# TensorE side of the up-projection of the convolution FFN: the four column passes emitted as straight-line code instead of a first pass plus a runtime loop

A Trainium2 kernel in raw Bass, reviewed for correctness before it was run.

## The reference

~~~python
import math
import jax
import jax.numpy as jnp
from jax import lax
import numpy as np
D_MODEL = 2048
BATCH = 1
SEQ = 256
DEPTH = 2
HEAD_DIM = 128
N_SLOTS = D_MODEL // HEAD_DIM
N_EVEN = (DEPTH + 1) // 2
N_ODD = DEPTH // 2
NSA_HEADS = 8
NSA_GROUPS = 2
NSA_HPG = NSA_HEADS // NSA_GROUPS
CMP_BLOCK = 32
CMP_STRIDE = 16
CMP_HIDDEN = 256
SEL_BLOCK = 64
SEL_TOP_N = 16
WINDOW = 512
MLA_HEADS = 8
MLA_Q_RANK = 512
MLA_KV_RANK = 256
MLA_NOPE = 128
MLA_ROPE = 64
MLA_V = 128
DSA_HEADS = 16
DSA_KV_HEADS = 4
IDX_HEADS = 16
IDX_DIM = 64
IDX_ROPE = 32
DSA_TOPK_MAX = 256
REL_BUCKETS = 32
REL_MAX_DIST = 128
FFN_HIDDEN = 4096
CONV_WIDTH = 3
ROPE_THETA = 10000.0
EPS = 1e-6
Q_BLOCK = 128
NEG = -1e30
FORCE = 1e9
EVEN_COLS = NSA_HEADS * HEAD_DIM + 6 * NSA_GROUPS * HEAD_DIM + 3 * NSA_HEADS + MLA_Q_RANK + MLA_KV_RANK + MLA_ROPE
EVEN_OUT = NSA_HEADS * HEAD_DIM + MLA_HEADS * MLA_V
ODD_COLS = DSA_HEADS * HEAD_DIM + 2 * DSA_KV_HEADS * HEAD_DIM + IDX_HEADS * IDX_DIM + IDX_DIM + IDX_HEADS
ODD_OUT = DSA_HEADS * HEAD_DIM
kernel_name = "hybrid_nsa_mla_dsa_convffn"
def _offsets(sizes):
    return [int(v) for v in np.cumsum(sizes)[:-1]]
def rms_norm(x, g):
    xf = x.astype(jnp.float32)
    y = xf * lax.rsqrt(jnp.mean(xf * xf, axis=-1, keepdims=True) + EPS)
    return (y * g.astype(jnp.float32)).astype(x.dtype)
def masked_softmax(logits, mask):
    lf = jnp.where(mask, logits.astype(jnp.float32), NEG)
    p = jax.nn.softmax(lf, axis=-1)
    return p * jnp.any(mask, axis=-1, keepdims=True)
def t5_bucket(dist):
    n = jnp.maximum(dist, 0)
    max_exact = REL_BUCKETS // 2
    nf = jnp.maximum(n, 1).astype(jnp.float32)
    large = max_exact + (jnp.log(nf / max_exact) / math.log(REL_MAX_DIST / max_exact)
                         * (REL_BUCKETS - max_exact)).astype(jnp.int32)
    large = jnp.minimum(large, REL_BUCKETS - 1)
    return jnp.where(n < max_exact, n, large)
def rope_tables(seq_len, dim):
    half = dim // 2
    inv = ROPE_THETA ** (-jnp.arange(half, dtype=jnp.float32) / half)
    ang = jnp.arange(seq_len, dtype=jnp.float32)[:, None] * inv[None, :]
    return jnp.cos(ang), jnp.sin(ang)
def apply_rope(x, cos, sin):
    half = x.shape[-1] // 2
    x1 = x[..., :half].astype(jnp.float32)
    x2 = x[..., half:].astype(jnp.float32)
    return jnp.concatenate([x1 * cos - x2 * sin, x1 * sin + x2 * cos], axis=-1).astype(x.dtype)
def ada_modulate(c, w, b):
    m = jax.nn.silu(c) @ w + b
    shift, scale, gate = jnp.split(m, 3, axis=-1)
    return shift[:, None], scale[:, None], gate[:, None]
def compress(x, pe, w1, b1, w2, b2):
    B_, S_, G_, d = x.shape
    ch = x.reshape(B_, S_ // CMP_STRIDE, CMP_STRIDE, G_, d)
    blk = jnp.concatenate([ch[:, :-1], ch[:, 1:]], axis=2) + pe[None, None, :, None, :]
    nc = blk.shape[1]
    flat = jnp.moveaxis(blk, 3, 2).reshape(B_, nc, G_, CMP_BLOCK * d)
    return jax.nn.gelu(flat @ w1 + b1) @ w2 + b2
def nsa_attention(q, k_cmp, v_cmp, k_slc, v_slc, k_win, v_win, gates, tbl):
    B_, S_, H_, d = q.shape
    G_, hpg = NSA_GROUPS, NSA_HPG
    nc = k_cmp.shape[1]
    ns = S_ // SEL_BLOCK
    n_sel = min(SEL_TOP_N, ns)
    nk_sel = n_sel * SEL_BLOCK
    scale = d ** -0.5
    cmp_start = jnp.arange(nc) * CMP_STRIDE
    cmp_end = cmp_start + CMP_BLOCK - 1
    blk_ids = jnp.arange(ns)
    sel_start = blk_ids * SEL_BLOCK
    overlap = jnp.clip(jnp.minimum(cmp_start[:, None] + CMP_BLOCK, sel_start[None, :] + SEL_BLOCK)
                       - jnp.maximum(cmp_start[:, None], sel_start[None, :]), 0, None
                       ).astype(jnp.float32) / CMP_BLOCK
    ks_blocks = k_slc.reshape(B_, ns, SEL_BLOCK, G_, d).transpose(0, 3, 1, 2, 4)
    vs_blocks = v_slc.reshape(B_, ns, SEL_BLOCK, G_, d).transpose(0, 3, 1, 2, 4)
    kw_pad = jnp.pad(k_win, ((0, 0), (WINDOW, 0), (0, 0), (0, 0)))
    vw_pad = jnp.pad(v_win, ((0, 0), (WINDOW, 0), (0, 0), (0, 0)))
    tbl_heads = tbl.reshape(REL_BUCKETS, G_, hpg)
    tbl_g = tbl_heads.transpose(1, 0, 2)
    b_ix = jnp.arange(B_)[:, None, None, None]
    g_ix = jnp.arange(G_)[None, :, None, None]
    off_blk = jnp.arange(SEL_BLOCK)
    off_win = jnp.arange(Q_BLOCK + WINDOW)
    def block(bi):
        q0 = bi * Q_BLOCK
        t = q0 + jnp.arange(Q_BLOCK)
        qb = lax.dynamic_slice_in_dim(q, q0, Q_BLOCK, axis=1).reshape(B_, Q_BLOCK, G_, hpg, d)
        gb = jax.nn.sigmoid(lax.dynamic_slice_in_dim(gates, q0, Q_BLOCK, axis=1).astype(jnp.float32)
                            ).reshape(B_, Q_BLOCK, G_, hpg, 3)
        dist_c = t[:, None] - cmp_end[None, :]
        bias_c = tbl_heads[t5_bucket(dist_c)].transpose(2, 3, 0, 1)
        s_c = jnp.einsum('bqghd,bkgd->bghqk', qb, k_cmp) * scale + bias_c
        p_c = masked_softmax(s_c, dist_c >= 0)
        o_c = jnp.einsum('bghqk,bkgd->bqghd', p_c.astype(v_cmp.dtype), v_cmp)
        imp = jnp.einsum('bghqk,kn->bgqn', p_c, overlap)
        tb = t // SEL_BLOCK
        forced = (blk_ids[None, :] == 0) | (blk_ids[None, :] == tb[:, None]) | (blk_ids[None, :] == tb[:, None] - 1)
        causal_blk = sel_start[None, :] <= t[:, None]
        score = jnp.where(forced, FORCE, jnp.where(causal_blk, imp, NEG))
        _, idx = lax.top_k(score, n_sel)
        k_g = ks_blocks[b_ix, g_ix, idx].reshape(B_, G_, Q_BLOCK, nk_sel, d)
        v_g = vs_blocks[b_ix, g_ix, idx].reshape(B_, G_, Q_BLOCK, nk_sel, d)
        pos_s = (idx[..., None] * SEL_BLOCK + off_blk).reshape(B_, G_, Q_BLOCK, nk_sel)
        dist_s = t[None, None, :, None] - pos_s
        bias_s = jnp.moveaxis(tbl_g[g_ix, t5_bucket(dist_s)], -1, 2)
        s_s = jnp.einsum('bqghd,bgqkd->bghqk', qb, k_g) * scale + bias_s
        p_s = masked_softmax(s_s, (dist_s >= 0)[:, :, None])
        o_s = jnp.einsum('bghqk,bgqkd->bqghd', p_s.astype(v_g.dtype), v_g)
        kw = lax.dynamic_slice_in_dim(kw_pad, q0, Q_BLOCK + WINDOW, axis=1)
        vw = lax.dynamic_slice_in_dim(vw_pad, q0, Q_BLOCK + WINDOW, axis=1)
        pos_w = q0 - WINDOW + off_win
        dist_w = t[:, None] - pos_w[None, :]
        mask_w = (pos_w[None, :] >= 0) & (dist_w >= 0) & (dist_w < WINDOW)
        bias_w = tbl_heads[t5_bucket(dist_w)].transpose(2, 3, 0, 1)
        s_w = jnp.einsum('bqghd,bkgd->bghqk', qb, kw) * scale + bias_w
        p_w = masked_softmax(s_w, mask_w)
        o_w = jnp.einsum('bghqk,bkgd->bqghd', p_w.astype(vw.dtype), vw)
        o = gb[..., 0:1] * o_c + gb[..., 1:2] * o_s + gb[..., 2:3] * o_w
        return o.reshape(B_, Q_BLOCK, H_ * d).astype(q.dtype)
    out = lax.map(block, jnp.arange(S_ // Q_BLOCK))
    return out.transpose(1, 0, 2, 3).reshape(B_, S_, H_ * d)
def mla_attention(q_nope, q_pe, k_nope, k_pe, v):
    B_, S_, H_, _ = q_nope.shape
    dv = v.shape[-1]
    scale = (MLA_NOPE + MLA_ROPE) ** -0.5
    kpos = jnp.arange(S_)
    def block(bi):
        q0 = bi * Q_BLOCK
        t = q0 + jnp.arange(Q_BLOCK)
        qn = lax.dynamic_slice_in_dim(q_nope, q0, Q_BLOCK, axis=1)
        qr = lax.dynamic_slice_in_dim(q_pe, q0, Q_BLOCK, axis=1)
        s = (jnp.einsum('bqhd,bkhd->bhqk', qn, k_nope) + jnp.einsum('bqhd,bkd->bhqk', qr, k_pe)) * scale
        p = masked_softmax(s, kpos[None, :] <= t[:, None])
        o = jnp.einsum('bhqk,bkhd->bqhd', p.astype(v.dtype), v)
        return o.reshape(B_, Q_BLOCK, H_ * dv)
    out = lax.map(block, jnp.arange(S_ // Q_BLOCK))
    return out.transpose(1, 0, 2, 3).reshape(B_, S_, H_ * dv)
def dsa_attention(q, k, v, iq, ik, iw, tbl):
    B_, S_, H_, d = q.shape
    kvh = k.shape[2]
    hpg = H_ // kvh
    k_sel = min(DSA_TOPK_MAX, S_ // 4)
    scale = d ** -0.5
    kpos = jnp.arange(S_)
    b_ix = jnp.arange(B_)[:, None, None]
    def block(bi):
        q0 = bi * Q_BLOCK
        t = q0 + jnp.arange(Q_BLOCK)
        iqb = lax.dynamic_slice_in_dim(iq, q0, Q_BLOCK, axis=1)
        iwb = lax.dynamic_slice_in_dim(iw, q0, Q_BLOCK, axis=1).astype(jnp.float32)
        rel = jax.nn.relu(jnp.einsum('bqhd,bkd->bqhk', iqb, ik).astype(jnp.float32))
        score = jnp.einsum('bqhk,bqh->bqk', rel, iwb)
        score = jnp.where(kpos[None, None, :] <= t[None, :, None], score, NEG)
        _, idx = lax.top_k(score, k_sel)
        kg = k[b_ix, idx]
        vg = v[b_ix, idx]
        dist = t[None, :, None] - idx
        bias = tbl[t5_bucket(dist)].reshape(B_, Q_BLOCK, k_sel, kvh, hpg).transpose(0, 3, 4, 1, 2)
        qb = lax.dynamic_slice_in_dim(q, q0, Q_BLOCK, axis=1).reshape(B_, Q_BLOCK, kvh, hpg, d)
        s = jnp.einsum('bqghd,bqkgd->bghqk', qb, kg) * scale + bias
        p = masked_softmax(s, (dist >= 0)[:, None, None])
        o = jnp.einsum('bghqk,bqkgd->bqghd', p.astype(vg.dtype), vg)
        return o.reshape(B_, Q_BLOCK, H_ * d)
    out = lax.map(block, jnp.arange(S_ // Q_BLOCK))
    return out.transpose(1, 0, 2, 3).reshape(B_, S_, H_ * d)
def even_mixer(h, rel_bias, w_in, w_out, nsa_qk_g, cmp_pe, cmp_w1, cmp_b1, cmp_w2, cmp_b2,
               mla_q_norm_g, mla_kv_norm_g, mla_w_uq, mla_w_ukv, mla_nope_g, mla_rope_g):
    B_, S_, _ = h.shape
    proj = h @ w_in
    sizes = (NSA_HEADS * HEAD_DIM, 6 * NSA_GROUPS * HEAD_DIM, 3 * NSA_HEADS, MLA_Q_RANK, MLA_KV_RANK, MLA_ROPE)
    q_n, kv_n, gate_n, cq, ckv, kpe = jnp.split(proj, _offsets(sizes), axis=-1)
    q_n = rms_norm(q_n.reshape(B_, S_, NSA_HEADS, HEAD_DIM), nsa_qk_g[0])
    kv_n = kv_n.reshape(B_, S_, 6, NSA_GROUPS, HEAD_DIM)
    k_cmp = rms_norm(compress(kv_n[:, :, 0], cmp_pe[0], cmp_w1[0], cmp_b1[0], cmp_w2[0], cmp_b2[0]), nsa_qk_g[1])
    v_cmp = compress(kv_n[:, :, 1], cmp_pe[1], cmp_w1[1], cmp_b1[1], cmp_w2[1], cmp_b2[1])
    k_slc = rms_norm(kv_n[:, :, 2], nsa_qk_g[1])
    k_win = rms_norm(kv_n[:, :, 4], nsa_qk_g[1])
    gates = gate_n.reshape(B_, S_, NSA_HEADS, 3)
    o_nsa = nsa_attention(q_n, k_cmp, v_cmp, k_slc, kv_n[:, :, 3], k_win, kv_n[:, :, 5], gates,
                          rel_bias[:, :NSA_HEADS])
    qf = (rms_norm(cq, mla_q_norm_g) @ mla_w_uq).reshape(B_, S_, MLA_HEADS, MLA_NOPE + MLA_ROPE)
    kvf = (rms_norm(ckv, mla_kv_norm_g) @ mla_w_ukv).reshape(B_, S_, MLA_HEADS, MLA_NOPE + MLA_V)
    cos, sin = rope_tables(S_, MLA_ROPE)
    q_nope = rms_norm(qf[..., :MLA_NOPE], mla_nope_g[0])
    q_pe = apply_rope(rms_norm(qf[..., MLA_NOPE:], mla_rope_g[0]), cos[:, None], sin[:, None])
    k_nope = rms_norm(kvf[..., :MLA_NOPE], mla_nope_g[1])
    k_pe = apply_rope(rms_norm(kpe, mla_rope_g[1]), cos, sin)
    o_mla = mla_attention(q_nope, q_pe, k_nope, k_pe, kvf[..., MLA_NOPE:])
    return jnp.concatenate([o_nsa, o_mla], axis=-1) @ w_out
def odd_mixer(h, rel_bias, w_in, w_out, qk_g):
    B_, S_, _ = h.shape
    proj = h @ w_in
    sizes = (DSA_HEADS * HEAD_DIM, DSA_KV_HEADS * HEAD_DIM, DSA_KV_HEADS * HEAD_DIM, IDX_HEADS * IDX_DIM, IDX_DIM, IDX_HEADS)
    q, k, v, iq, ik, iw = jnp.split(proj, _offsets(sizes), axis=-1)
    q = rms_norm(q.reshape(B_, S_, DSA_HEADS, HEAD_DIM), qk_g[0])
    k = rms_norm(k.reshape(B_, S_, DSA_KV_HEADS, HEAD_DIM), qk_g[1])
    v = v.reshape(B_, S_, DSA_KV_HEADS, HEAD_DIM)
    cos, sin = rope_tables(S_, IDX_ROPE)
    iq = iq.reshape(B_, S_, IDX_HEADS, IDX_DIM)
    iq = jnp.concatenate([apply_rope(iq[..., :IDX_ROPE], cos[:, None], sin[:, None]), iq[..., IDX_ROPE:]], axis=-1) * (IDX_DIM ** -0.5)
    ik = jnp.concatenate([apply_rope(ik[..., :IDX_ROPE], cos, sin), ik[..., IDX_ROPE:]], axis=-1)
    iw = iw * (IDX_HEADS ** -0.5)
    return dsa_attention(q, k, v, iq, ik, iw, rel_bias) @ w_out
def conv_ffn(h, w_up, conv_w, conv_b, w_down):
    S_ = h.shape[1]
    u = h @ w_up
    up = jnp.pad(u, ((0, 0), (CONV_WIDTH - 1, 0), (0, 0)))
    u = sum(conv_w[j] * up[:, j:j + S_] for j in range(CONV_WIDTH)) + conv_b
    gate, val = jnp.split(u, 2, axis=-1)
    return (jax.nn.silu(gate) * val) @ w_down
def setup_inputs(seed: int = 0) -> dict:
    key = jax.random.key(seed)
    ks = jax.random.split(key, 32)
    def w(k, shape, fan_in, mult=1.0):
        return jax.random.normal(k, shape, jnp.float32) * (mult * fan_in ** -0.5)
    def gain(k, shape):
        return 1.0 + 0.05 * jax.random.normal(k, shape, jnp.float32)
    def bias(k, shape, s=0.02):
        return s * jax.random.normal(k, shape, jnp.float32)
    D = D_MODEL
    return {
        "x": jax.random.normal(ks[0], (BATCH, SEQ, D), jnp.float32),
        "c": jax.random.normal(ks[1], (BATCH, D), jnp.float32),
        "rel_bias": bias(ks[2], (REL_BUCKETS, N_SLOTS), 0.5),
        "ada_w": w(ks[3], (DEPTH, 2, D, 3 * D), D, 0.5),
        "ada_b": bias(ks[4], (DEPTH, 2, 3 * D)),
        "norm_g": gain(ks[5], (DEPTH, 2, D)),
        "ev_w_in": w(ks[6], (N_EVEN, D, EVEN_COLS), D),
        "ev_w_out": w(ks[7], (N_EVEN, EVEN_OUT, D), EVEN_OUT),
        "nsa_qk_g": gain(ks[8], (N_EVEN, 2, HEAD_DIM)),
        "cmp_pe": bias(ks[9], (N_EVEN, 2, CMP_BLOCK, HEAD_DIM), 0.1),
        "cmp_w1": w(ks[10], (N_EVEN, 2, CMP_BLOCK * HEAD_DIM, CMP_HIDDEN), CMP_BLOCK * HEAD_DIM),
        "cmp_b1": bias(ks[11], (N_EVEN, 2, CMP_HIDDEN)),
        "cmp_w2": w(ks[12], (N_EVEN, 2, CMP_HIDDEN, HEAD_DIM), CMP_HIDDEN),
        "cmp_b2": bias(ks[13], (N_EVEN, 2, HEAD_DIM)),
        "mla_q_norm_g": gain(ks[14], (N_EVEN, MLA_Q_RANK)),
        "mla_kv_norm_g": gain(ks[15], (N_EVEN, MLA_KV_RANK)),
        "mla_w_uq": w(ks[16], (N_EVEN, MLA_Q_RANK, MLA_HEADS * (MLA_NOPE + MLA_ROPE)), MLA_Q_RANK),
        "mla_w_ukv": w(ks[17], (N_EVEN, MLA_KV_RANK, MLA_HEADS * (MLA_NOPE + MLA_V)), MLA_KV_RANK),
        "mla_nope_g": gain(ks[18], (N_EVEN, 2, MLA_NOPE)),
        "mla_rope_g": gain(ks[19], (N_EVEN, 2, MLA_ROPE)),
        "od_w_in": w(ks[20], (N_ODD, D, ODD_COLS), D),
        "od_w_out": w(ks[21], (N_ODD, ODD_OUT, D), ODD_OUT),
        "dsa_qk_g": gain(ks[22], (N_ODD, 2, HEAD_DIM)),
        "ffn_w_up": w(ks[23], (DEPTH, D, 2 * FFN_HIDDEN), D),
        "ffn_conv_w": w(ks[24], (DEPTH, CONV_WIDTH, 2 * FFN_HIDDEN), CONV_WIDTH),
        "ffn_conv_b": bias(ks[25], (DEPTH, 2 * FFN_HIDDEN)),
        "ffn_w_down": w(ks[26], (DEPTH, FFN_HIDDEN, D), FFN_HIDDEN),
    }
def reference(x, c, rel_bias, ada_w, ada_b, norm_g, ev_w_in, ev_w_out, nsa_qk_g, cmp_pe, cmp_w1, cmp_b1,
              cmp_w2, cmp_b2, mla_q_norm_g, mla_kv_norm_g, mla_w_uq, mla_w_ukv, mla_nope_g, mla_rope_g,
              od_w_in, od_w_out, dsa_qk_g, ffn_w_up, ffn_conv_w, ffn_conv_b, ffn_w_down):
    for i in range(DEPTH):
        j = i // 2
        shift, scale, gate = ada_modulate(c, ada_w[i, 0], ada_b[i, 0])
        h = rms_norm(x, norm_g[i, 0]) * (1.0 + scale) + shift
        if i % 2 == 0:
            mix = even_mixer(h, rel_bias, ev_w_in[j], ev_w_out[j], nsa_qk_g[j], cmp_pe[j], cmp_w1[j],
                             cmp_b1[j], cmp_w2[j], cmp_b2[j], mla_q_norm_g[j], mla_kv_norm_g[j],
                             mla_w_uq[j], mla_w_ukv[j], mla_nope_g[j], mla_rope_g[j])
        else:
            mix = odd_mixer(h, rel_bias, od_w_in[j], od_w_out[j], dsa_qk_g[j])
        x = x + gate * mix
        shift, scale, gate = ada_modulate(c, ada_w[i, 1], ada_b[i, 1])
        h = rms_norm(x, norm_g[i, 1]) * (1.0 + scale) + shift
        x = x + gate * conv_ffn(h, ffn_w_up[i], ffn_conv_w[i], ffn_conv_b[i], ffn_w_down[i])
    return x
_drawn_inputs = setup_inputs
def setup_inputs(seed=0):
    import zlib
    import numpy as np
    out = dict(_drawn_inputs(seed))
    spreads = {}
    factors = {'nsa_qk_g': 8.0,
     'cmp_pe': 6.564,
     'cmp_b1': 8.0,
     'cmp_b2': 8.0,
     'mla_q_norm_g': 8.0,
     'mla_kv_norm_g': 8.0,
     'mla_nope_g': 8.0,
     'mla_rope_g': 8.0,
     'dsa_qk_g': 8.0,
     'ffn_conv_b': 5.931,
     'rel_bias': 3.278}
    for name, (base, spread) in spreads.items():
        noise = np.random.default_rng([zlib.crc32(name.encode()), seed]).standard_normal(out[name].shape)
        drawn = base * np.exp(spread * noise) if base else spread * noise
        out[name] = jnp.asarray(drawn.astype(out[name].dtype))
    for name, factor in factors.items():
        out[name] = (out[name] * factor).astype(out[name].dtype)
    return out
~~~

## The kernel before

This version passed the check below.

Parts that the change does not touch are left out, as marked.

~~~python
import math
from contextlib import ExitStack, contextmanager
import numpy as np
import concourse.bass as bass
from concourse import mybir
F32 = mybir.dt.float32
F32R = mybir.dt.float32r
ALU = mybir.AluOpType
ACT = mybir.ActivationFunctionType
AX_X = mybir.AxisListType.X
P = 128
D = 2048
S = 256
ST = S // P
KT = D // P
HD = 128
NSA_H, NSA_G, MLA_H, DSA_H, DSA_KV = 8, 2, 8, 16, 4
Q_RANK, KV_RANK, ROPE = 512, 256, 64
IDX_H, IDX_D, IDX_ROPE = 16, 64, 32
BANK_TURNS = (0, 2, 1, 3)
BIAS_BANKS = (4, 5, 6, 7, 2, 0, 1, 3)
TOPK = min(256, S // 4)
CMP_BLOCK, CMP_STRIDE, CMP_HID = 32, 16, 256
NCMP = S // CMP_STRIDE - 1
FFN = 4096
FT = FFN // P
BUCKETS, SLOTS, MAX_DIST = 32, 16, 128
EPS, NEG = 1e-6, -1e30
TAKEN = -3e38
E_Q, E_KV, E_GATE = 0, NSA_H * HD, NSA_H * HD + 6 * NSA_G * HD
E_CQ = E_GATE + 3 * NSA_H
E_CKV, E_KPE = E_CQ + Q_RANK, E_CQ + Q_RANK + KV_RANK
E_COLS = E_KPE + ROPE
O_K = DSA_H * HD
O_V = O_K + DSA_KV * HD
O_IQ = O_V + DSA_KV * HD
O_IK = O_IQ + IDX_H * IDX_D
O_IW = O_IK + IDX_D
O_COLS = O_IW + IDX_H
NB = 512
UK = 1
LATENT = E_COLS - E_GATE
EV_BLOCKS = ((E_KV, NB), (E_KV + NB, NB), (E_KV + 2 * NB, NB), (E_GATE, LATENT // 2), (E_GATE + LATENT // 2, LATENT // 2), (0, NB), (NB, NB))
EV_ADA = (6, 11, 16, 20, 24, 28, 32, 43, 47, 51, 55, 61, 67, 71, 75, 79, 83, 87, 98, 102, 105, 108)
OD_BLOCKS = ((O_IQ, NB), (O_IQ + NB, 296), (O_IQ + NB + 296, 296), (O_K, NB), (0, NB), (NB, NB), (2 * NB, NB), (3 * NB, NB), (O_V, NB))
OD_NORMED = (3, 4, 5, 6, 7)
EARLY_GATE = 8
OD_ADA = (6, 10, 14, 18, 22, 31, 40, 48, 52, 61, 64, 67, 74, 86, 110, 114, 119, 124, 130, 135)
RING = 8
UNIT = UK * NB
ROWS = {}
# ... lines 52 to 56 left out
ROWS_A = _at
PE_COL = P
CW_COL = 2 * P
CB_COL = CW_COL + 2 * 3 * 2 * FT
PRM = CB_COL + 2 * 2 * FT
C_ID, C_CAUSAL = 0, P
C_CMASK = C_CAUSAL + S
C_VALID = C_CMASK + ST * NCMP
# ... lines 65 to 68 left out
C_COLS = C_SIN32 + ST * IDX_ROPE // 2
FWD0 = S - 1
FWD = 2 * S
def constants():
# ... lines 73 to 97 left out
    fold = np.tile(np.eye(32, dtype=np.float32), (4, 1))
# ... lines 99 to 102 left out
class Lane:
# ... lines 104 to 112 left out
    @contextmanager
    def loop(self, start, end, per, tail):
        base = {s: s.n for s in per}
        assert base[tail] > 0
        self.after()
        with self.eng.Fori(start, end) as i:
            for s, k in per.items():
                s.n = base[s] + (i - start) * k
# ... lines 121 to 125 left out
NATIVE = "ev_mid"
AHEAD = 6
# ... lines 128 to 144 left out
def trunk_program(nc, x, c, rel_bias, ada_w, ada_b, norm_g, ev_w_in, ev_w_out, nsa_qk_g, cmp_pe, cmp_w1, cmp_b1,
# ... lines 146 to 148 left out
    PLAN, SKIPPED = weight_plan()
    MIX, MIX_LATE = even_middle()
# ... lines 151 to 155 left out
    PAIRS_BEFORE = {(0, "in"): 0, (1, "in"): 8, (1, "out"): 16, (2, "in"): 32, (3, "in"): 40, (3, "out"): 48}
    GATE_SUMS = (0, 2, 3, 5, 6)
    ctx = ExitStack()
    with ctx:
        def sb(name, shape, dt=F32):
            return ctx.enter_context(nc.sbuf_tensor(name, shape, dt))
        def sem(name):
            return ctx.enter_context(nc.semaphore(name))
# ... lines 164 to 166 left out
        with nc.sbuf_tensor("hT", [P, KT, S], F32) as hT:
# ... lines 168 to 173 left out
        with nc.sbuf_tensor("ring", [P, RING, UNIT], F32) as ring:
# ... lines 175 to 192 left out
        NORMED = ST * O_COLS
        SPLIT = NORMED + ST * D
        def layout(*tensors):
            with ExitStack() as region:
                return [region.enter_context(nc.sbuf_tensor(*t)) for t in tensors]
# ... lines 198 to 215 left out
        ps = ctx.enter_context(nc.psum_tensor("ps", [P, 8, 512], F32))
# ... lines 217 to 222 left out
        KVF = MLA_H * 2 * HD
        QF = MLA_H * (HD + ROPE)
# ... lines 225 to 265 left out
        acc_bias = sem("acc_bias")
        unit_used = sig("unit_used")
        dve_s = sig("dve_s")
        ada_used = sig("ada_used")
# ... lines 270 to 299 left out
        STAGE_IN = ("ev_in", "up0", "od_in", "up1")
        FIRST_MOD, DIRECT = 2 * KT, 4
        MOD_PASSES = (0, 4, 0, 4)
        ONE, TWO = [(0, 1, 0), (1, 1, 0)], [(0, 2, 0), (1, 2, 0), (0, 2, 1), (1, 2, 1)]
        GATE4 = [(2, 4, k) for k in range(4)]
        MOD_PASS = ([], GATE4 + TWO, [], GATE4)
        MOD_REST = ([(2, k) for k in range(KT)] + [(t, k) for k in range(KT) for t in (0, 1)],
                    [(t, k) for k in range(8, KT) for t in (0, 1)],
                    [(2, k) for k in range(KT)] + [(t, k) for k in range(KT) for t in (0, 1)], [])
        GATE_UNITS = (KT, 4 * 8, KT, KT)
# ... lines 310 to 321 left out
        CLEARED = (2, 5, 8, 11, 12)
        EV_MEANS = ((0, 8), (8, 14), (16, 24), (24, 32))
# ... lines 324 to 327 left out
        CMP_REST = 0
        def unit_in_step(n_sub, m):
            return m % 2 == 1 or m in (8, 16, 24) if n_sub == 0 else m % 4 != 3
        EV_UNITS = []
        for h in range(NSA_H):
            EV_UNITS += [("slc", h), ("win", h), ("cmp", h), ("mla", h)]
        OD_UNITS = [("dsa", h) for h in range(DSA_H)]
# ... lines 335 to 358 left out
        EVA, ODA = Att("ev", EV_UNITS), Att("od", OD_UNITS)
        LAG = 3
        S_B, T_B, O_B, Q_B = 4, 5, 6, 7
# ... lines 362 to 384 left out
        SPLIT_AT, PRODUCT_AT = 4, 6
# ... lines 386 to 393 left out
        def _(sp):
# ... lines 395 to 421 left out
            def unit(idx, u, src, dst):
                if not (isinstance(idx, int) and idx < RING):
                    sp.wait_ge(unit_used.handle, idx - (RING - 1))
                sp.dma_start(dst, src).then_inc(landed[u % RING], 16)
            def matrix(first, w, units, c0, n, idx_extra=0):
# ... lines 427 to 444 left out
            def narrow(name, w, units):
                with sp.Fori(0, 2) as i:
                    for b in range(2):
                        matrix(PLAN[name] + units * b, w, units, i * (2 * NB) + b * NB, NB, i * (2 * units))
# ... lines 449 to 455 left out
            def up(name, w):
                with sp.Fori(0, 4) as i:
                    for s in range(2):
                        for gv in range(2):
# ... lines 460 to 474 left out
        def _(pool):
# ... lines 476 to 499 left out
            for n in range(4):
# ... lines 501 to 508 left out
                if MOD_PASSES[n] > 0:
                    with pool.Fori(0, MOD_PASSES[n]) as i:
                        for j, (t, step, k) in enumerate(MOD_PASS[n]):
                            load(first_mod(n) + j, n, t, i * step + k, i * per)
# ... lines 513 to 662 left out
        def _(pe):
# ... lines 664 to 677 left out
                                           hot[0:BUCKETS, d0:d0 + P], tbl[0:BUCKETS, 0:NSA_H], start=True, stop=True)
            lane.done(ins, cb_mm)
            def bias_bank(b):
                nc.tensor.matmul(ps[:, b, :].rearrange("p (s h) -> p s h", h=SLOTS), ident,
                                 causal[:, b * 32:(b + 1) * 32].unsqueeze(2).broadcast_to([P, 32, SLOTS]), start=True, stop=False,
                                 skip_group_check=True)
                for s in range(0, 32, 4):
                    d0 = FWD0 + P - (b * 32 + s)
                    ins = nc.tensor.matmul(ps[:, b, s * SLOTS:(s + 4) * SLOTS], hot[:, d0:d0 + P], tbl,
                                           start=False, stop=s == 28, skip_group_check=True)
                lane.done(ins, bias_mm)
            for b in BIAS_BANKS:
                if b == 0:
                    pe.wait_ge(prm_ok.handle, 4)
                if b == 3:
                    pe.wait_ge(cb_ok.handle, 1)
                bias_bank(b)
            pe.wait_ge(bias_ok.handle, 8)
            def column_sums(n):
                pe.wait_ge(ones_ok.handle, 1)
                for t in range(2):
                    pe.wait_ge(ada_used.handle, first_used(n) - 1 + t)
                    for j in range(4):
                        ins = nc.tensor.matmul(ps[32 * j:32 * j + 32, sums_bank(n) + t, :], ones[:, 0:32],
                                               acc[:, t, j * NB:(j + 1) * NB], start=True, stop=n > 0)
                if n == 0:
                    pe.wait_ge(cs_ok.handle, 1)
                    for m in range(FIRST_MOD - DIRECT, FIRST_MOD):
                        t, k = m % 2, m // 2
                        slot, landed_, turn = mod_slot(m)
                        pe.wait_ge(landed_, 16 * (turn + 1))
                        for j in range(4):
                            ins = nc.tensor.matmul(ps[32 * j:32 * j + 1, sums_bank(n) + t, :], cs[:, k:k + 1], slot[:, j * NB:(j + 1) * NB],
                                                   start=False, stop=k == KT - 1)
                lane.done(ins, sums_done)
            def column_turn(n):
                pe.wait_ge(sums_row.handle, n + 1)
                for t in range(2):
                    for j in range(4):
                        ins = nc.tensor.transpose(ps[:, sums_bank(n) + t, j * P:(j + 1) * P], mrow[:, t, j * P:(j + 1) * P], ident)
                lane.done(ins, cols_done)
            def normed(n, banks):
                for b in banks:
                    if n == 0:
                        pe.wait_ge(xn_ok.handle, 2 * (b // 2 + 1))
                    else:
                        pe.wait_ge(xn_ok.handle, 2 + 6 * n + (1, 2, 4, 6)[b // 2])
                        if b < 4:
                            pe.wait_ge(xn_act.handle, 2 * (n - 1) + b // 2 + 1)
                    if b == (3 if n == 0 else 2):
                        pe.wait_ge(modc_ok.handle, 2 * (n + 1))
                    again = 4 if n == 0 else 6
                    if b >= again:
                        pe.wait_ge((hT_act if b % 2 == 0 else hT_dve).handle, 8 * n + 2 * ((b - again) // 2 + 1))
                    for k in range(2):
                        for t in range(ST):
                            ins = nc.tensor.transpose(ps[:, turn_bank(n, b), k * S + t * P:k * S + (t + 1) * P],
                                                      xn[:, t, (2 * b + k) * P:(2 * b + k + 1) * P], ident)
                    lane.done(ins, xT)
            def parts_of(hi, lo):
                return tuple((lambda k, t, x=x: x[:, k, t * P:(t + 1) * P]) for x in (hi, lo))
            def parts_of_heads(att):
                return (lambda k, t: head_hi(att, att.kt.index(k), t)), (lambda k, t: hT_lo[:, k, t * P:(t + 1) * P])
            h_parts, act_parts = parts_of(hT_hi, hT_lo), parts_of(act_hi, act_lo)
            def rows_block(name, first, units, n, bank, left, extra=0, pairs_before=None, part=None):
                for u in range(*(part or (0, units))):
                    g = PLAN[name] + first + u
                    if pairs_before is not None:
                        pe.wait_ge(h_lo.handle, pairs_before + u // 2 + 1)
                    w_hi, w_lo = (r[:, g % RING, 0:UK * n].rearrange("p (k n) -> p k n", k=UK)
                                  for r in (ring_hi, ring_lo))
                    for k in range(UK):
                        start, stop = u == 0 and k == 0, u == units - 1 and k == UK - 1
                        pe.wait_ge(hi_ok.handle, extra * UK + nth(name, first + u, k))
                        for t in range(ST):
                            o = ps[:, bank + t, 0:n]
                            hi, lo = (x(u * UK + k, t) for x in left)
                            nc.tensor.matmul(o, hi, w_hi[:, k, :], start=start, stop=False)
                            nc.tensor.matmul(o, lo, w_hi[:, k, :], start=False, stop=False)
                        pe.wait_ge(lo_ok.handle, extra * UK + nth(name, first + u, k))
                        for t in range(ST):
                            ins = nc.tensor.matmul(ps[:, bank + t, 0:n], left[0](u * UK + k, t), w_lo[:, k, :], start=False, stop=stop)
                    lane.done(ins, unit_used)
            def gate_rows(n, js=range(4)):
                pe.wait_ge(ada_used.handle, first_used(n) + GATE_UNITS[n])
                for j in js:
                    ins = nc.tensor.matmul(ps[:, (6 + j % 2) if n % 2 == 0 else 4 + j, :], ones[:, :], acc[:, 2, j * NB:(j + 1) * NB],
                                           start=True, stop=True)
                lane.done(ins, gate_red)
            def warm(products, bank):
                for _ in range(products):
                    nc.tensor.matmul(ps[:, bank, :], ones[:, :], con[:, 0:NB], start=True, stop=True)
            def keep_warm(n):
                bank = 3 if n % 2 == 0 else 1
                pe.wait_ge(res_out.handle, 4 * n + (2 if n % 2 == 0 else 3))
                warm(6, bank)
            def head_product(name, att, left):
                def product(q, b):
                    kt, at, start, stop = att.kt[q], 2 * q + b, q == 0, q == KT - 1
                    w_hi, w_lo = (x[:, (PLAN[name] + at) % RING, :] for x in (ring_hi, ring_lo))
                    pe.wait_ge(hi_ok.handle, nth(name, at, 0))
                    for t in range(ST):
                        hi, lo = (x(kt, t) for x in left)
                        nc.tensor.matmul(ps[:, 2 * b + t, :], hi, w_hi, start=start, stop=False)
                        nc.tensor.matmul(ps[:, 2 * b + t, :], lo, w_hi, start=False, stop=False)
                    pe.wait_ge(lo_ok.handle, nth(name, at, 0))
                    for t in range(ST):
                        ins = nc.tensor.matmul(ps[:, 2 * b + t, :], left[0](kt, t), w_lo, start=False, stop=stop)
                    lane.done(ins, unit_used)
                return product
            def turn_compressed():
                for g in range(NSA_G):
                    ins = nc.tensor.transpose(ps[:, 6, g * NCMP:(g + 1) * NCMP], kc[:, g * HD:(g + 1) * HD], con[0:NCMP, C_ID:C_ID + NCMP])
                lane.done(ins, kc_T)
                pe.wait_ge(kcT_ok.handle, 1)
            def heads_out(name, n, att):
                left = parts_of_heads(att)
                pe_attention(pe, lane, att, head_product(name, att, left), {2: turn_compressed} if n == 0 else {})
                gate_rows(n, range(0, 2))
                rows_block(name, 2 * KT, KT, NB, 4, left, part=(0, 6))
                pe.wait_ge(gate_ok.handle, 4 * n + 2)
                gate_rows(n, range(2, 4))
                rows_block(name, 2 * KT, KT, NB, 4, left, part=(6, KT))
                pe.wait_ge(gate_ok.handle, 4 * n + 4)
                pe.wait_ge(res_out.handle, 4 * n + 1)
                rows_block(name, 3 * KT, KT, NB, 0, left, part=(0, 7))
                column_sums(n + 1)
                rows_block(name, 3 * KT, KT, NB, 0, left, part=(7, 12))
                column_turn(n + 1)
                rows_block(name, 3 * KT, KT, NB, 0, left, part=(12, KT))
                keep_warm(n)
            def down(name, n):
                rows_block(name, 0, FT, NB, 0, act_parts, pairs_before=PAIRS_BEFORE[n, "out"])
                pe.wait_ge(up_pair.handle, 32 * (n // 2 + 1))
                gate_rows(n)
                rows_block(name, FT, FT, NB, 2, act_parts)
                for b in range(2):
                    pe.wait_ge(res_out.handle, 4 * n + 1 + b)
                    if b == 0 or n == 3:
                        rows_block(name, FT * (2 + b), FT, NB, 2 * b, act_parts)
                    else:
                        pe.wait_ge(gate_ok.handle, 4 * (n + 1))
                        column_sums(n + 1)
                        rows_block(name, FT * (2 + b), FT, NB, 2 * b, act_parts, part=(0, 6))
                        column_turn(n + 1)
                        rows_block(name, FT * (2 + b), FT, NB, 2 * b, act_parts, part=(6, FT))
                        keep_warm(n)
            def up(name, f):
                def one_pass(i):
                    for s in range(2):
                        if f > 0 or not isinstance(i, int):
                            pe.wait_ge(up_pair.handle, i * 8 + (32 * f + 4 * s - 4))
                        for gv in range(2):
                            for u in range(KT):
                                at = 2 * KT * s + KT * gv + u
                                g = PLAN[name] + at
                                if isinstance(i, int) and at in (2, 4):
                                    normed(2 * f + 1, (5 + at // 2,))
                                if isinstance(i, int) and at < KT:
                                    pe.wait_ge(h_lo.handle, PAIRS_BEFORE[2 * f + 1, "in"] + u // 2 + 1)
                                w_hi, w_lo = (r[:, g % RING, :].rearrange("p (k n) -> p k n", k=UK) for r in (ring_hi, ring_lo))
                                for k in range(UK):
                                    kt = u * UK + k
                                    o = [ps[:, 4 * s + 2 * gv + q // 2, (q % 2) * S:(q % 2 + 1) * S] for q in range(4)]
                                    pe.wait_ge(hi_ok.handle, i * (4 * KT) + nth(name, at, k))
                                    for q in range(4):
                                        hi = w_hi[:, k, q * P:(q + 1) * P]
                                        start = u == 0 and k == 0 and q % 2 == 0
                                        nc.tensor.matmul(o[q], hi, hT_hi[:, kt, :], start=start, stop=False, skip_group_check=True)
                                        nc.tensor.matmul(o[q], hi, hT_lo[:, kt, :], start=False, stop=False, skip_group_check=True)
                                    pe.wait_ge(lo_ok.handle, i * (4 * KT) + nth(name, at, k))
                                    for q in range(4):
                                        ins = nc.tensor.matmul(o[q], w_lo[:, k, q * P:(q + 1) * P], hT_hi[:, kt, :], start=False,
                                                               stop=u == KT - 1, skip_group_check=True)
                                lane.done(ins, unit_used)
                one_pass(0)
                with lane.loop(1, 4, {unit_used: 4 * KT}, unit_used) as i:
                    one_pass(i)
            def even_in():
                def beside(i):
                    if i == 30:
                        pe.wait_ge(proj_out.handle, 1)
                        for a in range(2):
                            for g in range(NSA_G):
                                for t in range(ST):
                                    ins = nc.tensor.transpose(ps[:, 6 + a, g * S + t * P:g * S + (t + 1) * P],
                                                              ev[:, t, kv_col(a, g):kv_col(a, g) + HD], ident)
                        lane.done(ins, ek_T)
                    if i == 76:
                        pe.wait_ge(flat_ok.handle, 10)
                        pe.wait_ge(ev_nrm.handle, 4)
                        for j, (which, g) in enumerate(((2, 0), (2, 1), (4, 0), (4, 1))):
                            for t in range(ST):
                                ins = nc.tensor.transpose(ps[:, 6 + j // 2, (j % 2) * S + t * P:(j % 2) * S + (t + 1) * P],
                                                          ev[:, t, kv_col(which, g):kv_col(which, g) + HD], ident)
                        lane.done(ins, ek_T)
                    if i == 105:
                        pe.wait_ge(ev_nrm.handle, 12)
                        for b in range(2):
                            latent_turn(4 + b, E_CQ + 2 * b * P)
                for j, (c0, n) in enumerate(EV_BLOCKS):
                    if j >= 2:
                        pe.wait_ge(proj_out.handle, j - 1)
                    for u in range(KT):
                        beside(KT * j + u)
                        rows_block("ev_in", KT * j, KT, n, 2 * (j % 2), h_parts, pairs_before=PAIRS_BEFORE[0, "in"] if j == 0 else None,
                                   part=(u, u + 1))
            def latent_turn(bank, col):
                for k in range(2):
                    for t in range(ST):
                        ins = nc.tensor.transpose(ps[:, bank, k * S + t * P:k * S + (t + 1) * P],
                                                  ev[:, t, col + k * P:col + (k + 1) * P], ident)
                lane.done(ins, ek_T)
            def even_mixer():
                pe.wait_ge(ek_ok.handle, 4)
                latent_turn(5, E_CKV)
                pe.wait_ge(proj_out.handle, 6)
                for t in range(ST):
                    ins = nc.tensor.transpose(ps[0:ROPE, 3, t * P:(t + 1) * P], ev[:, t, E_KPE:E_KPE + ROPE], ident)
                lane.done(ins, ek_T)
                def fold(a):
                    pe.wait_ge(quarter_ok.handle, a + 1)
                    for hc in range(2):
                        ins = nc.tensor.matmul(ps[:, 7, (2 * a + hc) * 32:(2 * a + hc) * 32 + NSA_G * NCMP],
                                               quarters[:, a, hc * P:(hc + 1) * P], fold4[:, 0:NSA_G * NCMP], start=True, stop=True)
                    lane.done(ins, fold_mm)
                def mix(units):
                    for kind, a, u in units:
                        g = mix_end(kind, a, u) - 1
                        if (kind, a, u) == ("cmp", 1, 0):
                            pe.wait_ge(ek_ok.handle, 9)
                        if (kind, a, u) == ("cmp", 1, 8):
                            fold(0)
                        if kind == "mla" and u == 0 and a < 2:
                            pe.wait_ge(proj_out.handle if a == 0 else ek_ok.handle, 7 if a == 0 else 9)
                        if kind == "mla" and a >= 2 and u == 0:
                            pe.wait_ge(mla_out.handle, a - 1)
                        wait_unit(g)
                        if kind == "cmp":
                            w = ring[:, g % RING, :].rearrange("p (l n) -> p l n", l=2)
                            for l in range(2):
                                at = 2 * u + l
                                rows_at = 32 * (at % 4)
                                ins = nc.tensor.matmul(ps[rows_at:rows_at + 32, 4 + a, 0:CMP_HID], flat[:, a, at, :], w[:, l, :],
                                                       start=at < 4, stop=at >= CMP_BLOCK - 4)
                        else:
                            w = ring[:, g % RING, :].rearrange("p (k n) -> p k n", k=UK)
                            first, tiles = (0, Q_RANK // P) if a < 3 else (12, KV_RANK // P)
                            for k in range(UK):
                                kt = u * UK + k
                                for t in range(ST):
                                    left = (cqT if a < 3 else hT)[:, first + kt, t * P:(t + 1) * P]
                                    ins = nc.tensor.matmul(ps[:, 2 * (a % 2) + t, :], left, w[:, k, :],
                                                           start=kt == 0, stop=kt == tiles - 1)
                        lane.done(ins, unit_used)
                mix(MIX)
                mix(MIX_LATE[:2])
                fold(1)
                mix(MIX_LATE[2:4])
                pe.wait_ge(hid_ok.handle, 4)
                for a in range(2):
                    for g in range(NSA_G):
                        o = ps[0:NCMP, 4 + a, g * HD:(g + 1) * HD]
                        for hc in range(2):
                            nc.tensor.matmul(o, hid[:, a, hc, g * NCMP:(g + 1) * NCMP], w2[:, a, hc, :], start=hc == 0, stop=False)
                        ins = nc.tensor.matmul(o, ones[0:1, 0:NCMP], b2[0:1, a * HD:(a + 1) * HD], start=False, stop=True)
                lane.done(ins, kc_T)
                mix(MIX_LATE[4:])
                pe.wait_ge(kc_ok.handle, 2)
                pe.wait_ge(vc_ok.handle, 1)
                pe.wait_ge(gates_ok.handle, 1)
                pe.wait_ge(ev_nrm.handle, 16)
                heads_out("ev_out", 0, EVA)
            def odd_in():
                def pair_T(p):
                    if p >= 2:
                        pe.wait_ge(iq_ok.handle, p - 1)
                    for t in range(ST):
                        ins = nc.tensor.transpose(ps[:, 4 + p % 2, t * P:(t + 1) * P], od[:, t, O_IQ + p * P:O_IQ + (p + 1) * P], ident)
                    lane.done(ins, iq_T)
                def index_logits(hh):
                    if hh >= 2:
                        pe.wait_ge(irel.handle, hh - 1)
                    p, r = hh // 2, slice((hh % 2) * IDX_D, (hh % 2 + 1) * IDX_D)
                    nc.tensor.matmul(ps[:, 6 + hh % 2, 0:S], iqT[r, p % 2, P:2 * P], ikT[r, 0:S], start=True, stop=True)
                    ins = nc.tensor.matmul(ps[:, 6 + hh % 2, S:S + P], iqT[r, p % 2, 0:P], ikT[r, 0:P], start=True, stop=True)
                    lane.done(ins, idx_mm)
                def beside(i):
                    if i == 59:
                        pe.wait_ge(irope.handle, 3)
                        for t in range(ST):
                            ins = nc.tensor.transpose(ps[:, 6, t * P:(t + 1) * P], ikd[:, t, :], ident)
                        lane.done(ins, ik_T)
                        pair_T(0)
                    p, at = divmod(i - 62, 3)
                    if at == 0 and 0 <= p < IDX_H // 2:
                        if p + 1 < IDX_H // 2:
                            pair_T(p + 1)
                        pe.wait_ge(ik_ok.handle, 1)
                        pe.wait_ge(iq_ok.handle, p + 1)
                        index_logits(2 * p)
                        index_logits(2 * p + 1)
                    if i == 112:
                        pe.wait_ge(iq_ok.handle, IDX_H // 2)
                        pe.wait_ge(od_nrm.handle, 2)
                        for j in range(DSA_KV):
                            for t in range(ST):
                                ins = nc.tensor.transpose(ps[:, 4 + j // 2, (j % 2) * S + t * P:(j % 2) * S + (t + 1) * P],
                                                          od[:, t, O_K + j * HD:O_K + (j + 1) * HD], ident)
                        lane.done(ins, dk_T)
                for part in ((0, 2), (2, 4), (4, KT)):
                    rows_block("od_in", 0, KT, NB, 0, h_parts, pairs_before=PAIRS_BEFORE[2, "in"], part=part)
                    if part[0] < 4:
                        normed(2, (6 + part[0] // 2,))
                for j, (c0, n) in enumerate(OD_BLOCKS):
                    if j == 0:
                        continue
                    if j >= 2:
                        pe.wait_ge(proj_out.handle, 7 + j - 1)
                    for u in range(KT):
                        beside(KT * j + u)
                        rows_block("od_in", KT * j, KT, n, 2 * (j % 2), h_parts, part=(u, u + 1))
            def odd_mixer():
                pe.wait_ge(dk_ok.handle, DSA_KV)
                pe.wait_ge(sel_ok.handle, 1)
                pe.wait_ge(ident_ok.handle, 1)
                heads_out("od_out", 2, ODA)
            for n in range(4):
                normed(n, range(3))
                if n == 0:
                    warm(20, 0)
                    column_sums(n)
                    column_turn(n)
                normed(n, range(3, 8 if n == 0 else 6))
                if n == 0:
                    even_in()
                    even_mixer()
                elif n == 2:
                    odd_in()
                    odd_mixer()
                else:
                    up(f"up{n // 2}", n // 2)
                    pe.wait_ge(up_pair.handle, 32 * (n // 2) + 28)
                    down(f"down{n // 2}", n)
        @block.scalar
        def _(act):
            lane = Lane(act)
            def run(sig_, out_, in_, f, chain=False, **kw):
                if chain:
                    lane.after()
                ins = nc.scalar.activation(out_, in_, f, **kw)
                if sig_ is not None:
# ... lines 1030 to 1199 left out
            def even_in():
                def blk(j):
                    c0, n = EV_BLOCKS[j]
                    act.wait_ge(unit_used.handle, PLAN["ev_in"] + KT * (j + 1))
                    for t in range(ST):
                        run(proj_out if t == 1 else None, ev[:, t, c0:c0 + n], ps[:, 2 * (j % 2) + t, 0:n], ACT.Copy)
# ... lines 1206 to 1239 left out
            def even_mixer():
# ... lines 1241 to 1260 left out
                def quarter(a):
                    act.wait_ge(unit_used.handle, mix_end("cmp", a, 15))
                    run(quarter_ok, quarters[:, a, :], ps[:, 4 + a, 0:CMP_HID], ACT.Copy)
                def mla_evict(b):
                    act.wait_ge(unit_used.handle, mix_end("mla", b, 3 if b < 3 else 1))
                    for t in range(ST):
                        d = qf[:, t, b * NB:(b + 1) * NB] if b < 3 else kvf[:, t, (b - 3) * NB:(b - 2) * NB]
# ... lines 1268 to 1310 left out
            def odd_in():
                def blk(j):
                    c0, n = OD_BLOCKS[j]
                    act.wait_ge(unit_used.handle, PLAN["od_in"] + KT * (j + 1))
                    for t in range(ST):
                        run(proj_out if t == 1 else None, od[:, t, c0:c0 + n], ps[:, 2 * (j % 2) + t, 0:n], ACT.Copy)
# ... lines 1317 to 1373 left out
            def up(name, f):
                def one_pass(i):
                    for s in range(2):
                        first = isinstance(i, int) and s == 0
                        for u in range(2 * KT):
                            if not (first and u < AHEAD):
                                high(name, 2 * KT * s + u, i * (4 * KT))
                            if not first and u % 8 == 5:
                                if u == 5:
                                    act.wait_ge(cw_ok.handle, i * 4 + (16 * f + 2 * s))
                                    act.wait_ge(unit_used.handle, i * (4 * KT) + (PLAN[name] + 2 * KT * s))
                                up_tile(f, 4 * s - 4 + u // 8, u // 8, 1 - s, i * 8)
                one_pass(0)
                with lane.loop(1, 4, {hi_ok: 4 * KT * UK, up_conv: 8, up_silu: 8}, hi_ok) as i:
                    one_pass(i)
                highs(f"down{f}", 0, AHEAD)
                act.wait_ge(cw_ok.handle, 16 * (f + 1))
                act.wait_ge(unit_used.handle, PLAN[name] + 16 * KT)
            for n in range(4):
                normed(n)
# ... lines 1394 to 1405 left out
        def _(dve):
# ... lines 1407 to 1521 left out
            def residual(name, n, units, b):
                if b == 0 or (n % 2 == 0 and b == 2):
                    dve.wait_ge(gate_ok.handle, 4 * n + (2 if n % 2 == 0 and b == 0 else 4))
                heads = n % 2 == 0
                dve.wait_ge(unit_used.handle, PLAN[name] + units * (2 if heads and b == 0 else b + 1))
                cols, bank = slice(b * NB, (b + 1) * NB), (0, 2, 4 if heads else 0, 0 if heads else 2)[b]
                lane.after()
# ... lines 1529 to 1853 left out
            def up(name, f):
# ... lines 1855 to 1859 left out
                def four(i, step, at):
                    return slice(at, at + 4) if isinstance(i, int) else bass.ds(i * step + at, 4)
                def one_pass(i):
                    loop_cs(n, i)
                    j = 0
                    for s in range(2):
# ... lines 1866 to 1868 left out
                        for u in range(2 * KT):
# ... lines 1870 to 1875 left out
                            if u % 8 == 1 and due(u // 8, 4, per // 2):
                                loop_unit(n, j, i)
                                j += 1
                one_pass(0)
                with lane.loop(1, 4, {dve_s: (2 if n < 3 else 1) + 8 * 3, cw_ok: 4, gconv: 8, up_pair: 8, lo_ok: 4 * KT * UK, ada_used: per}, lo_ok) as i:
                    one_pass(i)
                lows(f"down{f}", 0, AHEAD)
            first_sums()
# ... lines 1884 to 1898 left out
INPUTS = ["x", "c", "rel_bias", "ada_w", "ada_b", "norm_g", "ev_w_in", "ev_w_out", "nsa_qk_g", "cmp_pe", "cmp_w1", "cmp_b1",
          "cmp_w2", "cmp_b2", "mla_q_norm_g", "mla_kv_norm_g", "mla_w_uq", "mla_w_ukv", "mla_nope_g", "mla_rope_g",
          "od_w_in", "od_w_out", "dsa_qk_g", "ffn_w_up", "ffn_conv_w", "ffn_conv_b", "ffn_w_down"]
def kernel(**inputs):
    import concourse.bacc as bacc
    from concourse.bass_utils import run_bass_kernel_spmd
    nc = bacc.Bacc("TRN2", target_bir_lowering=False, num_devices=1)
    arrays = {n: np.ascontiguousarray(inputs[n]) for n in INPUTS} | constants()
    aps = {n: nc.dram_tensor(f"in_{n}", a.shape, mybir.dt.from_np(a.dtype), kind="ExternalInput").ap() for n, a in arrays.items()}
    out = nc.dram_tensor("out", (1, S, D), F32, kind="ExternalOutput").ap()
# ... lines 1909 to 1912 left out
~~~

## The change

The up-projection runs four identical passes of 64 weight units each on TensorE. The first pass was emitted on its own and the other three through `lane.loop(1, 4, ...)`. The change emits all four from Python with `for i in range(4): one_pass(i)`. TensorE then has no branch or loop register here, and every semaphore target becomes a constant, while ACT and DVE keep their loops.

~~~diff
--- before.py
+++ after.py
@@ -849,10 +849,9 @@
                                     for q in range(4):
                                         ins = nc.tensor.matmul(o[q], w_lo[:, k, q * P:(q + 1) * P], hT_hi[:, kt, :], start=False,
                                                                stop=u == KT - 1, skip_group_check=True)
                                 lane.done(ins, unit_used)
-                one_pass(0)
-                with lane.loop(1, 4, {unit_used: 4 * KT}, unit_used) as i:
+                for i in range(4):
                     one_pass(i)
             def even_in():
                 def beside(i):
                     if i == 30:
~~~

## The check

The check is the build for the chip, then a run in the instruction-level simulator with its race detector on. The run must end, and the outputs must be finite and agree with the reference within bounds. The ways it can end:

A. it passes
B. a data race: two accesses to the same memory (SBUF, PSUM or DRAM) that nothing orders, a PSUM bank conflict among them
C. a semaphore race: a wait that different increments can meet, or an increment or clear that is not ordered with a wait and can change what the wait sees
D. deadlock or hang: instructions wait on each other for ever, whether the build finds the cycle, the simulator stops, or the run times out
E. NaN or inf turns up in an output or on the way
F. wrong values: finite, but they differ from the reference by more than the check allows
G. a read of memory that was never written or still holds another tile's data, or an access out of bounds
H. the build refuses the kernel: no space, an operand or instruction that the hardware rules do not allow, or a check of the builder such as low-precision accumulation
I. the chip stops the program with an error

## The review, before the run

The only edit is how `one_pass` is called on TensorE. Its argument was the integer 0 once and then a loop register. Now it is an integer four times. The body uses `isinstance(i, int)` to mean "this is the first pass", so each such test must be checked for i = 1, 2, 3.

**Accumulator reuse, `up0`.** The guard is `if f > 0 or not isinstance(i, int): pe.wait_ge(up_pair.handle, i * 8 + (32 * f + 4 * s - 4))`. For f = 0 it is now false in every pass. The waits for 4, 8 (i = 1), 12, 16 (i = 2) and 20, 24 (i = 3) are gone. They released banks 0–3 or 4–7 after the previous contents were convolved. ACT tile reads precede the later `high` conversions in program order, so `hi_ok` may partly cover ACT. `up_pair` is counted in DVE's loop, and the first write of a half waits only on `hi_ok`. Whether `lo_ok` of the preceding half's last unit covers DVE's reads depends on lines not shown. For `up1` the wait stays, because f > 0.

**Repeated transposes.** `if isinstance(i, int) and at in (2, 4): normed(2 * f + 1, (5 + at // 2,))` finishes transposes 6 and 7 inside the first pass. It now runs in all four passes.
- Its waits on `xn_ok` and on `hT_act` or `hT_dve` are monotone and already met, so nothing holds the copies back.
- Each copy writes `ps[:, turn_bank(n, b), ...]` at units 2 and 4 of half 0. Banks 0 and 1 are accumulating then, so the target should be among 2–7.
- Banks 4–7 at that moment hold half 1 of the previous pass. ACT reads it only at u = 5, 13, 21, 29 of this half, through `up_tile(..., 1 - s, ...)`, and DVE reads it in the same span.
- ACT's wait, `i * (4 * KT) + (PLAN[name] + 2 * KT * s)`, only says that the earlier half is finished. It does not order the read against these transposes.
- If the target lies in 4–7, this is an unordered write against reads and a same-bank conflict. The PSUM page of the Trainium skill says the hardware does not arbitrate such accesses.
- The copies also reread `xn`, possibly after its space has been given to something else.

**Count of `xT`.** Each extra `normed` call ends in `lane.done(ins, xT)`. Two calls in three passes add 6, so `xT` stands at 22 instead of 16 when n = 2 begins. Evictions that expect 8n + b + 1 would find b = 0..5 already met and read banks before the transposes. This is unordered too, even if `turn_bank` chose 2 or 3 above.

**Closed suspicions.**
- `unit_used`: 2·2·16 = 64 increments per pass, the old `4 * KT`; the total is unchanged.
- Ring slots: 64 is a multiple of `RING` = 8, so `g % RING` is right in each pass.
- `hi_ok` and `lo_ok`: `i * (4 * KT) + nth(...)` gives the same numbers with an integer i.
- The extra `h_lo` waits name pairs already finished; they are redundant.
- Deadlock: no wait got a larger target and no increment was lost, so a hang is unlikely.
- Shapes, dtypes and the arithmetic of the products are untouched, and a Python integer is legal in every wait.
- Semaphore race: `xT` still has a single incrementing engine on the lines shown. The surplus counts release readers early, which shows as a memory race.

Wrong values would follow if the run went on, but the detector should report the unordered PSUM access first, in the second pass of `up0`.

The least trusted place is the set of `isinstance(i, int)` tests in TensorE's `up`, above all the `normed` call and the `up_pair` guard.

A 1%, B 88%, C 3%, D 2%, E 1%, F 3%, G 1%, H 1%, I 0%.

Forecast: B

## The result

The version failed with a data race.

~~~text
PsumBankConflict: PSUM bank conflict (core 0): Activation READ(ps) and the earlier PE WRITE(ps) both use PSUM bank 4, partitions 0-31, and nothing orders them: the earlier instruction is PE instruction #2547 and engine Activation is only synchronized with PE instructions through #2522. Two engines may not access one 2048-byte PSUM bank within the same 32-partition quadrant at the same time, reads included and whether or not their bytes overlap (here partitions 0-127 on PE and 0-127 on Activation): the bank is one single-ported RAM per partition and the hardware does not arbitrate. On trn2 the NEFF runs to completion and NRT reports TRAINIUM_NC_ERROR_TYPE_PSUM_COLLISION (NRT_EXEC_COMPLETED_WITH_ERR, code 1004), a colliding read can return corrupted data and a colliding Activation or DVE write is mostly dropped; measured for every pairing of a PE write, an Activation read or write and a DVE read or write in one block, clean across quadrants and across banks. Order the two with a semaphore wait, or put them on different banks. (neuron-cc's scheduler fences such pairs, in a pass concourse does not run; Tile serializes the accesses to each PSUM bank.)
Prior Instruction I-7132 :  PE Matmult wait:S[hT_act]>=10 out=[dt.float32@ps_set+2048:[[4096, 128], [1, 128]]] in=[dt.float32@con_set:[[608, 128], [1, 128]], dt.float32@side_set+1536:[[7168, 128], [1, 128]]] start_tensor_calc=True stop_tensor_calc=True is_transpose=True tile_size=(128, 128) tile_position=(0, 0) 
Current Instruction I-19181 : ACT Activation wait:S[up_pair]>=R[Activation_tmp_19178] out=[dt.float32@cbuf_set:[[1024, 128], [1, 256]]] in=[dt.float32@ps_set+2048:[[4096, 128], [1, 256]], dt.float32@cw_now_set+56:[[64, 128], [1, 1]], dt.float32@cw_now_set+48:[[64, 128], [1, 1]], 0] func=ActivationFunctionType.Identity 
~~~

## The repair

A later version passed the same check. Against the failing version:

~~~diff
--- before.py
+++ after.py
@@ -819,27 +819,27 @@
                         pe.wait_ge(gate_ok.handle, 4 * (n + 1))
                         column_sums(n + 1)
                         rows_block(name, FT * (2 + b), FT, NB, 2 * b, act_parts, part=(0, 6))
                         column_turn(n + 1)
                         rows_block(name, FT * (2 + b), FT, NB, 2 * b, act_parts, part=(6, FT))
                         keep_warm(n)
             def up(name, f):
                 def one_pass(i):
                     for s in range(2):
-                        if f > 0 or not isinstance(i, int):
+                        if f > 0 or i > 0 or s > 0:
                             pe.wait_ge(up_pair.handle, i * 8 + (32 * f + 4 * s - 4))
                         for gv in range(2):
                             for u in range(KT):
                                 at = 2 * KT * s + KT * gv + u
                                 g = PLAN[name] + at
-                                if isinstance(i, int) and at in (2, 4):
+                                if i == 0 and at in (2, 4):
                                     normed(2 * f + 1, (5 + at // 2,))
-                                if isinstance(i, int) and at < KT:
+                                if i == 0 and at < KT:
                                     pe.wait_ge(h_lo.handle, PAIRS_BEFORE[2 * f + 1, "in"] + u // 2 + 1)
                                 w_hi, w_lo = (r[:, g % RING, :].rearrange("p (k n) -> p k n", k=UK) for r in (ring_hi, ring_lo))
                                 for k in range(UK):
                                     kt = u * UK + k
                                     o = [ps[:, 4 * s + 2 * gv + q // 2, (q % 2) * S:(q % 2 + 1) * S] for q in range(4)]
                                     pe.wait_ge(hi_ok.handle, i * (4 * KT) + nth(name, at, k))
                                     for q in range(4):
                                         hi = w_hi[:, k, q * P:(q + 1) * P]
                                         start = u == 0 and k == 0 and q % 2 == 0
~~~

## Which parts matter

Each of these was run through the same check:

- only the part of the repair at lines 828 to 828 (from `if f > 0 or not isinstance(i, int):`) of the failing version: failed with a data race, as before
- only the part of the repair at lines 834 to 836 (from `if isinstance(i, int) and at in (2, 4):`) of the failing version: passed the check

## Why

**The fault.** `one_pass` used `isinstance(i, int)` to mean "first pass". That held while later passes got a loop register. `for i in range(4):` hands it an integer every time, so the tests became true in all four passes. The harmful one is `if isinstance(i, int) and at in (2, 4):`, which now repeats `normed(2 * f + 1, (5 + at // 2,))` in passes 1 to 3.

**How the message arises.** The tool's PE instruction is a transpose with `wait:S[hT_act]>=10`. In `normed`, the `hT_act` target for n = 1, b = 6 is 8 + 2·((6 − 6)//2 + 1) = 10, so this is the call at unit 2 of `up0`. It writes `ps_set+2048`, which is 4 × 512 and hence bank 4. Its four transposes cover all 512 columns.

The ACT read waits on `up_pair` against a register, so it belongs to ACT's loop, in passes 1 to 3. `up_tile(f, 4 * s - 4 + u // 8, u // 8, 1 - s, i * 8)` at s = 0, u = 5 reads the previous pass's half 1, whose first bank is 4. Its wait `i * (4 * KT) + (PLAN[name] + 2 * KT * s)` reaches only to the end of the previous pass.

The numbers agree if only matmuls and transposes are counted. Each unit has 12 matmuls, so units 0 and 1 of a pass add 24 after #2522, giving #2546. The first repeated transpose is then #2547, as printed.

Nothing holds PE back. The `xn_ok` and `hT_act` targets were met in the first pass. PE needs ACT's `high` only through unit 1 to get there, while ACT reads the tile after `high` for unit 5.

**The repair.** The run of lines 834 to 836 alone passed; the run of line 828 alone failed as before. So the cure lies in 834 to 836. Within them, `if i == 0 and at in (2, 4):` removes the extra transposes. That is a real cure: the write no longer exists in the later passes, as in the version that passed before the change. It also removes six surplus `xT` increments per `up` call.

The change to the `h_lo` test drops waits that were already satisfied. No run separates it from the `normed` test.

The `up_pair` guard on line 828 did not decide the result. The run with 834 to 836 alone still lacks every `up_pair` wait in `up0`, and it passed. The code shown explains part of that. ACT converts the first unit of a half only after the last tile read it makes during the half before, which empties the banks that the new half writes, and PE waits for that `hi_ok`. DVE's order presumably comes through `lo_ok`, in lines left out. In pass 0 of `up0`, the new `s > 0` clause adds only a wait for 0.

**Not settled.** Which later pass the report belongs to is not stated; pass 1 is the first that could give it. What the surplus `xT` counts would have done to later evictions was not reached. `turn_bank` is left out; only the tool shows bank 4.

## On a chip

It can do harm: the PSUM page of the Trainium skill says a PE write against an ACT read in one bank and quadrant at the same time raises a collision error (status 1004) and can return wrong data. The code adds that the repeated transposes overwrite all 512 columns of bank 4, so if they land before ACT's read, the convolution is fed transposes of whatever `xn` then holds, even when no cycle collides.

## The review in hindsight

The forecast was right, and the review named the cause. The deciding step was to treat `isinstance(i, int)` as a first-pass test and re-evaluate each use for i = 1, 2, 3. That exposed `normed` running in every pass. It then compared the transposes at units 2 and 4 with ACT's reads at u = 5, and noted that ACT's wait "only says that the earlier half is finished. It does not order the read against these transposes." The tool reported exactly that pair, on bank 4. With `turn_bank` left out, the conditional "If the target lies in 4–7" was as far as the code allowed.

One flaw is minor. The closing lines put "the `normed` call and the `up_pair` guard" together as least trusted, but the run without the `up_pair` waits in `up0` passed. The review had half the reason in hand when it wrote that `hi_ok` "may partly cover ACT". Following ACT's order further, from the last `up_tile` at u = 29 to the next half's first `high`, would have covered the ACT tile reads as far as the shown lines go and left DVE open.

## What to carry to other kernels

When a runtime loop is unrolled into Python, search the body for tests on the type of the loop variable: a test that meant "first pass" becomes true in every pass. Work inserted once beside a loop, such as transposes into a borrowed PSUM bank, is safe only while that bank is free, and waits for unchanged targets on counters that never go down do not hold back a second copy of it. Check what the bank holds at the repeat and which wait orders its reader against the new write. A missing explicit wait may be covered by another chain, so run each part of a repair alone before blaming it.
